# A change to a kernel

A Trainium2 kernel in raw Bass. Each change is traced through the code before it is run; then its result is given, and at the end why.

## The inputs

From the reference program:

~~~python
D_MODEL = 1024
BATCH = 1
SEQ = 256
DEPTH = 2
CHUNK = 64
Q_BLOCK = 128
SPARSE_Q_BLOCK = 64
TOKEN_BLOCK = 128
D_MIX = D_MODEL
DIFF_WIDTH = D_MIX // 2
DSA_WIDTH = D_MIX - DIFF_WIDTH
DIFF_HEAD_DIM = 64
DIFF_V_DIM = 2 * DIFF_HEAD_DIM
DIFF_HEADS = DIFF_WIDTH // DIFF_V_DIM
DSA_HEAD_DIM = 64
DSA_HEADS = DSA_WIDTH // DSA_HEAD_DIM
IDX_HEADS = 4
IDX_DIM = 64
IDX_TOPK_MAX = 256
DIFF_QK_COLS = DIFF_HEADS * 2 * DIFF_HEAD_DIM
DIFF_V_COLS = DIFF_HEADS * DIFF_V_DIM
DSA_COLS = DSA_HEADS * DSA_HEAD_DIM
IDX_Q_COLS = IDX_HEADS * IDX_DIM
IN_WIDTHS = (DIFF_QK_COLS, DIFF_QK_COLS, DIFF_V_COLS, DSA_COLS, DSA_COLS, DSA_COLS, IDX_Q_COLS, IDX_DIM, IDX_HEADS)
V_SEGMENTS = (2, 5)
IN_COLS = sum(IN_WIDTHS)
PEER_HEADS = 8
PEER_N_KEYS = 128
PEER_N_EXPERTS = PEER_N_KEYS * PEER_N_KEYS
PEER_QUERY_DIM = 256
PEER_HALF_DIM = PEER_QUERY_DIM // 2
PEER_TOPK = 16
PLE_DIM = 256
LN_EPS = 1e-5
DEEPNORM_ALPHA = (2 * DEPTH) ** 0.25
DEEPNORM_BETA = (8 * DEPTH) ** -0.25
~~~

The reference program's inputs, by name, type and shape:

~~~text
x: float32 [1, 256, 1024]
p: float32 [2, 1, 256, 256]
ln_in_g: float32 [1024]
ln_in_b: float32 [1024]
w_in: float32 [2, 1024, 3396]
w_out: float32 [2, 1024, 1024]
diff_lambda: float32 [2, 4, 64]
diff_subln_g: float32 [2, 128]
ln1_g: float32 [2, 1024]
ln1_b: float32 [2, 1024]
peer_wq: float32 [2, 1024, 2048]
peer_subkeys: float32 [2, 8, 2, 128, 128]
peer_u: float32 [2, 16384, 1024]
peer_v: float32 [2, 16384, 1024]
ple_wg: float32 [2, 1024, 1024]
ple_bg: float32 [2, 1024]
ple_wp: float32 [2, 256, 1024]
ln2_g: float32 [2, 1024]
ln2_b: float32 [2, 1024]
~~~

## The kernel

This version passes the check below. Parts that the changes do not touch are left out, as marked.

~~~python
from contextlib import ExitStack
import numpy as np
import concourse.bass as bass
from concourse import mybir
F32 = mybir.dt.float32
U32 = mybir.dt.uint32
ALU = mybir.AluOpType
ACT = mybir.ActivationFunctionType
AX = mybir.AxisListType
D = 1024
T = 128
SEQ = 256
TILES = SEQ // T
DEPTH = 2
KC = D // 128
CHUNK = 64
DH = 64
DIFF_HEADS, DSA_HEADS, IDX_HEADS = 4, 8, 4
DV = 128
# ... lines 20 to 22 left out
PK = 16
HALVES = 2 * PH
SLOTS = PH * PK
NEXP = NKEYS * NKEYS
PLE = 256
EPS = 1e-5
ALPHA = (2 * DEPTH) ** 0.25
# ... lines 30 to 35 left out
RUNS = DEPTH * TILES
# ... lines 37 to 39 left out
U_SQ, U_IQ, U_IK, U_V, U_WO, U_WQ = 8, 16, 18, 19, 27, 35
# ... lines 41 to 46 left out
BLOCKS = 4
BT = T // BLOCKS
QUADS = SLOTS // 4
PAIRS = 2 * QUADS
RING = 8
GROUPS = [(0, 1), (1, 1), (2, 2), (4, 2), (6, 2)]
GS = 2 * PK
# ... lines 54 to 59 stand in the diff
        self.keys = T * (self.tile + 1)
        self.key = (stage, n)
MIX = [Run("mix", n) for n in range(RUNS)]
CLOSE = [Run("close", n) for n in range(RUNS)]
def score_banks(run, part):
    name, i = part[:2], int(part[2])
    return [f"{name}{2 * i}", f"{name}{2 * i + 1}"] if i <= run.tile else []
def banks_of(run, part):
# ... lines 68 to 70 left out
        return [f"dpt{i}" for i in range(run.tile + 1)]
    if part in ("spt0", "spt1"):
        per = run.tile + 1
        return [f"spt{per * int(part[3]) + i}" for i in range(per)]
    if part[:2] in ("pq", "ps") or part[:4] == "perm":
# ... lines 76 to 84 stand in the diff
            "mix0a": ["mix0"], "mix1p": ["mix1"], "mix1a": [] if run is MIX[0] else ["mix1"], "gb0": ["gb0", "gb1"], "gb1": ["gb2", "gb3"], "h1T": ["h1T0", "h1T1"],
            "rT": ["rT0", "rT1"], "ple": ["ple0", "ple1"]}.get(part, [])
def units_of(part):
    pairs = {"dq": 0, "dk": 4, "sq": U_SQ, "sk": U_SQ + 4, "dv": U_V, "sv": U_V + 4}
    if part[:2] in pairs and part[2:] in ("0", "1"):
        u = pairs[part[:2]] + 2 * int(part[2])
        return [u, u + 1]
    if part[:3] == "mix" and part != "mix1p":
        u = U_WO + 4 * int(part[3]) + 2 * "ab".index(part[4])
        return [u, u + 1]
    if part[:2] == "pq":
        u = U_WQ + 2 * (GROUPS[int(part[2])][0] + "ab".index(part[3]))
        return [u, u + 1]
    if part in ("g0a", "g0b", "g1a", "g1b"):
        u = 4 * int(part[1]) + 2 * "ab".index(part[2])
        return [u, u + 1]
    return {"idx": [U_IQ, U_IQ + 1, U_IK], "ple": [8, 9], "ps0": [U_SK], "ps3": [U_SK + 1]}.get(part, [])
# ... lines 102 to 137 left out
CLOSE_PLAN = [
    ("crows", None, 0, None), ("rT", 0, 1, None), ("ple", 1, 2, None), ("g0a", 2, None, None), ("g0b", 3, 4, None),
    ("g1a", 4, None, None), ("g1b", 5, 6, None), ("gb0", 6, 7, None), ("gb1", 7, 8, None),
    ("blend0", None, None, 7), ("blend1", None, None, 8), ("n2a", None, 10, 9), ("n2b", None, None, 11),
]
CLOSE_LAST = [
    ("crows", None, 0, None), ("rT", 1, 2, None), ("ple", 3, 4, None), ("g0a", 7, None, None), ("g0b", 9, 10, None),
# ... lines 145 to 157 stand in the diff
             "h1T pq0a ps0 C0a pq1a hx0 ps1 hx1 hx2 hx3").split()
START_DVE = ("embed0 ds0 ix sel0 sel1 wts0 wts1 sel2 sel3 far rms rms2 ss0 merge embed1 n1a n1b A0a B0a C0a C0b perm0").split()
FIRST_PLAN = [
    ("pq2b", 0, 1, None), ("pq3a", 1, None, None), ("ps2", 2, 3, None), ("pq3b", 2, 3, None),
    ("ps3", 4, 5, None), ("pq4a", 4, None, None), ("pq4b", 5, 6, None), ("ps4", 7, 8, None),
# ... lines 163 to 180 left out
    def lay(phase, rows, run, moved=int):
# ... lines 182 to 199 left out
        for phase in range(1, RUNS + 1):
# ... lines 201 to 204 left out
    for phase in range(RUNS + 2):
        for p, part, run in PLAN["PE"][phase]:
# ... lines 207 to 210 left out
def count_uses():
    bank, unit, b, w = {}, {}, 0, 0
    for part, run in pe_order():
# ... lines 214 to 227 left out
        unit[CLOSE[3].key, k] = unit[CLOSE[2].key, k]
    for run in MIX[1::2]:
# ... lines 230 to 232 left out
BANK, UNIT = count_uses()
class Count:
    def __init__(self, sem):
        self.sem, self.n = sem, 0
    def one(self):
        self.n += 1
        return 1
def build(nc, t):
    x_d, out_d, uv_d, wmix_d, wclose_d, prm_d, pT_d, fixed_d = (
        t[k] for k in ("x", "out", "uv", "wmix", "wclose", "prm", "pT", "fixed"))
    ctx = ExitStack()
    with ctx:
        def sb(name, shape, dt=F32):
            return ctx.enter_context(nc.sbuf_tensor(name, shape, dt))
        def sem(name):
            return ctx.enter_context(nc.semaphore(name))
        rows = sb("rows", [128, RING, 2 * D])
# ... lines 250 to 255 left out
        val = sb("val", [128, TILES, D])
        iw = sb("iw", [128, IDX_HEADS])
        h, res, mixed = (sb(n, [128, D]) for n in ("h", "res", "mixed"))
        xT = sb("xT", [128, KC, T])
        sc = sb("sc", [128, 8, SEQ])
        ex = sb("ex", [128, 8, SEQ])
        probsT = sb("probsT", [128, 16, T])
        prm = sb("prm", [PROWS, D])
        selrow = sb("selrow", [PROWS, 4, 128])
        dpar = sb("dpar", [128, 4 * DH + DV])
        pT = sb("pT", [128, 2, 2, T])
        fixed = sb("fixed", [128, FCOLS])
        dg, idg = sb("dg", [128, RING, BT]), sb("idg", [128, 2, 4, BT])
# ... lines 269 to 273 left out
        stats, mv, rstd = sb("stats", [128, 2, 6]), sb("mv", [128, 2]), sb("rstd", [128, 3])
# ... lines 275 to 282 left out
        g_of = sb("g_of", [128, 2, SLOTS])
        dots, gel = sb("dots", [128, RING]), sb("gel", [128, RING])
        acc = ctx.enter_context(nc.psum_tensor("acc", [128, D], F32))
# ... lines 286 to 288 left out
        pT_landed = [sem(f"pT_landed{i}") for i in range(2)]
# ... lines 290 to 294 left out
        row_landed = [sem(f"row_landed{i}") for i in range(RING)]
# ... lines 296 to 301 left out
        ms_ready, rms_ready, left_ready, right_ready = (
            sem(n) for n in ("ms_ready", "rms_ready", "left_ready", "right_ready"))
        var_ready, rstd_ready = sem("var_ready"), sem("rstd_ready")
        best_ready, gexp_ready, chosen_ready, rows_picked = (
            sem(n) for n in ("best_ready", "gexp_ready", "chosen_ready", "rows_picked"))
# ... lines 307 to 312 stand in the diff
        ident = fixed[:, F_ID:F_ID + 128]
        ident_a = fixed[:, F_IDA:F_IDA + 128]
        ident32 = fixed[:, F_ID32:F_ID32 + BT]
# ... lines 316 to 321 stand in the diff
            for phase in range(RUNS + 2):
                todo = PLAN[engine][phase]
                if not 1 <= phase <= RUNS:
                    for _, part, run in todo:
                        part_of(part, run)
                    continue
                for p in range(PAIRS):
# ... lines 329 to 335 stand in the diff
        def taken_at(run, name):
            b, before = BANK[run.key, name]
            return bank_taken[b], before + 1
        def bank_of(run, name):
            b, _ = BANK[run.key, name]
            return banks[b], bank_taken[b]
# ... lines 342 to 347 left out
        for g, (h0, nh) in enumerate(GROUPS):
            closes[U_WQ + 2 * (h0 + nh) - 1] = f"pq{g}"
        closes_c = {3: "gate0", 7: "gate1", 8: "ple0", 9: "ple1"}
        block_done, n_used = {}, 0
        for part, run in pe_order():
            for k in [] if run is CLOSE[3] else units_of(part):
                name = (closes if run.stage == "mix" else closes_c).get(k)
                if name is None:
# ... lines 356 to 362 stand in the diff
            sp.dma_start(rows[:, 0, :], prm_d[P_IN:P_IN + 2, :].rearrange("a d -> (a d)")[None, :].broadcast_to([128, 2 * D])
                         ).then_inc(lnin_landed, 16)
            def load(run, units):
                slot, before, _ = UNIT[run.key, units[0]]
                if before > 0:
                    sp.wait_ge(*block_done[slot, before - 1])
                table, i = (wmix_d, MIX_BLOCKS.index(units)) if run.stage == "mix" else (wclose_d, CLOSE_BLOCKS.index(units))
                w = len(units) * D
                sp.dma_start(place_of(slot)[:, 0:w], table[run.layer, i][:, 0:w]).then_inc(block_landed[slot], 16)
            def load_pT(n):
                if n >= 2:
                    sp.wait_ge(*full_at(CLOSE[n - 2], "ple1"))
                sp.dma_start(pT[:, n % 2].rearrange("p a k -> p (a k)"), pT_d[n]).then_inc(pT_landed[n % 2], 16)
# ... lines 376 to 382 stand in the diff
                if part == "dv1" and run is MIX[0]:
                    sp.dma_start(hx[:, 1, :], x_d[1]).then_inc(x1_landed, 16)
                    sp.dma_start(rows[:, 1, :], prm_d[P_LN1:P_LN1 + 2, :].rearrange("a d -> (a d)")[None, :].broadcast_to([128, 2 * D])
                                 ).then_inc(ln1_landed, 16)
                    load_pT(0)
# ... lines 388 to 409 stand in the diff
                        pool.indirect_dma_start(
                            out=rows[:, slot, :], out_offset=None, in_=uv_d[phase // TILES],
                            in_offset=bass.IndirectOffsetOnAxis(ap=rows_of[:, phase % 2, 4 * q + c:4 * q + c + 1], axis=0),
                        ).then_inc(row_landed[slot], 16)
        @block.scalar
        def _(act):
            A = nc.scalar.activation
            def take(run, name, out, cols=slice(0, 512), func=ACT.Copy, last=True):
                act.wait_ge(*full_at(run, name))
                bk, taken = bank_of(run, name)
                src = bk[:, cols]
                if len(out.shape) == 3:
                    src = src.rearrange("p (c t) -> p c t", c=out.shape[1])
                ins = A(out, src, func)
                if last:
                    ins.then_inc(taken, 1)
                return ins
            def root():
                roots.one()
                act.wait_ge(var_ready, roots.n)
                A(rstd[:, 2:3], rstd[:, 1:2], ACT.Sqrt).then_inc(rstd_ready, 1)
# ... lines 431 to 433 left out
            def all_blocks(buf):
                return buf[:].rearrange("p c t -> p (c t)")
            def gb_half(run, i):
                return flat(sc, 512 * i, 512 * i + 512) if run.stage == "mix" else quarter(probsT, i)
            def chooser(i, row):
                return A(selrow[:, i, :], ident[0:PROWS, row:row + 1].broadcast_to([PROWS, 128]), ACT.Copy)
            def taking(run):
                act.wait_ge(pair_done, PAIRS * (run.n + 1))
                for i in range(2):
                    A(res[:, 512 * i:512 * i + 512], acc[:, 512 * i:512 * i + 512], ACT.Copy).then_inc(acc_taken, 1)
# ... lines 444 to 450 stand in the diff
                        act.wait_ge(ident_landed, 16)
                    chooser(S_PAR, P_PAR + run.layer)
                    chooser(S_G, P_LN1 + 2 * run.layer)
                    chooser(S_B, P_LN1 + 2 * run.layer + 1).then_inc(rows_ready, 1)
# ... lines 455 to 461 left out
                if part == "par":
                    take(run, "par", dpar[:], slice(0, 4 * DH + DV), last=False).then_inc(par_ready, 1)
                    act.wait_ge(par_ready, n + 1)
                    act.sem_inc(taken_at(run, "par")[0], 1)
# ... lines 466 to 510 left out
                if part == "rms":
                    act.wait_ge(ms_ready, n + 1)
                    A(ssq[:, 4:8], ssq[:, 0:4], ACT.Sqrt).then_inc(rms_ready, 1)
                if part in ("gb0", "gb1"):
                    for name in banks_of(run, part):
                        take(run, name, gb_half(run, int(name[2])))
                    if part == "gb1":
                        act.wait_ge(*taken_at(run, "gb2"))
                        act.wait_ge(*taken_at(run, "gb3"))
# ... lines 520 to 525 left out
                if part[:2] in ("pq", "ps"):
                    g = int(part[2])
                    h0, nh = GROUPS[g]
                    lists = probsT if part[:2] == "pq" else keys
                    take(run, part[:3], lists[:, 2 * h0:2 * h0 + 2 * nh, :].rearrange("p c t -> p (c t)"), slice(0, 2 * nh * T))
                if part[0] == "C":
                    g = int(part[1])
# ... lines 533 to 540 stand in the diff
                if part in ("g0b", "g1b"):
                    i = int(part[1])
                    take(run, f"gate{i}", mixed[:, 512 * i:512 * i + 512], func=ACT.Sigmoid)
                if part == "ple" and run.layer:
                    for i in range(2):
                        take(run, f"ple{i}", val[:, run.tile, 512 * i:512 * i + 512])
                if part == "hx":
                    if n:
                        act.wait_ge(dot_ready, 4 * QUADS * n)
# ... lines 550 to 554 left out
                    spread_out(run, int(part[2]))
            def spread_out(run, c):
                for half, name in enumerate(banks_of(run, f"hx{c}")):
                    take(run, name, hx[:, c, 512 * half:512 * half + 512])
                for name in banks_of(run, f"hx{c}"):
# ... lines 560 to 574 stand in the diff
            walk("ACT", part_of, pair_of)
        @block.vector
        def _(dve):
            V = nc.vector
            L = Count(dve_link)
            norms = Count(var_ready)
            gbs = Count(gb_ready)
            def settle(back=0):
                dve.wait_ge(L.sem, L.n - back)
            def half_of(buf, i):
                return buf[:, 512 * i:512 * i + 512]
            def stat(i, src, waits=()):
                for w in waits:
                    dve.wait_ge(*w)
                V.bn_stats(stats[:, i, :], src).then_inc(L.sem, L.one())
            def norm_a(srcs, out, gains, gain_waits):
                settle()
                V.bn_aggr(mv[:], stats[:].rearrange("p a s -> p (a s)")).then_inc(L.sem, L.one())
                settle()
                V.tensor_scalar(rstd[:, 0:1], mv[:, 1:2], EPS, None, ALU.add).then_inc(L.sem, L.one())
                settle()
                V.reciprocal(rstd[:, 1:2], rstd[:, 0:1]).then_inc(var_ready, norms.one())
# ... lines 597 to 601 left out
            def norm_b(out, shifts, done):
                dve.wait_ge(rstd_ready, norms.n)
# ... lines 604 to 609 left out
            gb = probsT[:].rearrange("p a k -> p (a k)")
# ... lines 611 to 632 left out
            def part_of(part, run):
# ... lines 634 to 654 left out
                if part in ("ds0", "ds1") and score_banks(run, part):
                    slope = slopes(DIFF_HEADS)
                    first = 4 * int(part[2])
                    for m, name in enumerate(score_banks(run, part)):
                        bk, taken = bank_of(run, name)
                        dve.wait_ge(*full_at(run, name))
                        for a in range(per):
                            hd = first // 2 + a
                            ins = V.scalar_tensor_tensor(sc[:, 2 * hd + m, 0:nk], distances(run), -slope[hd] / SCALE,
# ... lines 664 to 672 left out
                if part == "ix":
# ... lines 674 to 677 left out
                    for i in range(IDX_HEADS):
# ... lines 679 to 681 left out
                        ins = V.scalar_tensor_tensor(iscore[:, 0:nk], relu[:, nk * i:nk * i + nk], iw[:, j:j + 1],
# ... lines 683 to 713 left out
                if part in ("ss0", "ss1") and score_banks(run, part):
# ... lines 715 to 719 left out
                    for m, name in enumerate(score_banks(run, part)):
                        bk, taken = bank_of(run, name)
                        dve.wait_ge(*full_at(run, name))
                        for a in range(per):
                            hd = first + 2 * a + m
                            ins = V.scalar_tensor_tensor(sc[:, hd, 0:nk], far[:, 0:nk], -slope[hd] / SCALE,
# ... lines 726 to 734 left out
                if part == "rms":
                    dve.wait_ge(*taken_at(run, "dpv"))
                    for hd in range(DIFF_HEADS):
                        cols = mixed[:, DV * hd:DV * hd + DV]
# ... lines 739 to 746 left out
                if part == "rms2":
# ... lines 748 to 750 left out
                    for hd in range(DIFF_HEADS):
                        cols = mixed[:, DV * hd:DV * hd + DV]
                        V.scalar_tensor_tensor(cols, cols, ssq[:, hd:hd + 1], dpar[:, 4 * DH:], ALU.mult, ALU.mult).then_inc(left_ready, 1)
                if part == "merge":
# ... lines 755 to 757 left out
                    bk, taken = bank_of(run, "spv")
# ... lines 759 to 764 left out
                if part in ("n1a", "n1b"):
                    buf = rows[:, 1, :] if n == 0 else flat(sc, 0, 2 * D)
                if part == "n1a":
# ... lines 768 to 774 left out
                    for i in range(2):
                        dve.sem_inc(taken_at(run, f"mix{i}")[0], 1)
# ... lines 777 to 780 left out
                if part[:4] == "perm":
                    g = int(part[4])
                    h0, nh = GROUPS[g]
                    gs = PK * nh
                    bk, taken = bank_of(run, part)
                    dve.wait_ge(*full_at(run, part))
                    src = bk[:, 0:2 * gs].rearrange("p (c w i) -> p w i c", c=BLOCKS, w=2)
                    at = slice(PK * h0, PK * h0 + gs)
                    V.tensor_copy(rows_of[:, n % 2, at].rearrange("p (i c) -> p i c", c=BLOCKS), src[:, 0]).then_inc(rows_picked, 1)
                    V.tensor_copy(g_of[:, n % 2, at].rearrange("p (i c) -> p i c", c=BLOCKS), src[:, 1]).then_inc(taken, 1)
                    dve.wait_ge(*taken_at(run, part))
                if part in ("blend0", "blend1"):
                    i = int(part[5])
                    dve.wait_ge(*taken_at(run, f"gate{i}"))
                    bk, taken = bank_of(run, f"ple{i}")
                    if run.layer:
                        dve.wait_ge(*taken_at(run, f"ple{i}"))
                        V.tensor_tensor(half_of(mixed, i), half_of(mixed, i), half_of(val[:, run.tile, :], i), ALU.mult).then_inc(L.sem, L.one())
                        settle()
                    else:
                        dve.wait_ge(*full_at(run, f"ple{i}"))
                        V.tensor_tensor(half_of(mixed, i), half_of(mixed, i), bk[:], ALU.mult).then_inc(taken, 1)
# ... lines 803 to 817 stand in the diff
            keys = ex[:].rearrange("p a k -> p (a k)").rearrange("p (c k) -> p c k", k=NKEYS)
            cand = sc[:].rearrange("p h (a b) -> p h a b", a=PK)
            def choose(step, g, which, run):
                n = run.n
                h0, nh = GROUPS[g]
                gs = PK * nh
                hd = h0 + "ab".index(which) if step in "AB" else h0
                if step == "A":
                    dve.wait_ge(*taken_at(run, f"ps{g}"))
                    top16([(keys[:, c, :], v16[:, c, :], i16[:, c, :]) for c in (2 * hd, 2 * hd + 1)])
                    V.tensor_copy(i16f[:, 2 * hd:2 * hd + 2, :], i16[:, 2 * hd:2 * hd + 2, :]).then_inc(L.sem, L.one())
                if step == "B":
                    V.tensor_tensor(cand[:, hd], v16[:, 2 * hd, :, None].broadcast_to([128, PK, PK]),
                                    v16[:, 2 * hd + 1, None, :].broadcast_to([128, PK, PK]), ALU.add).then_inc(L.sem, L.one())
# ... lines 832 to 837 left out
                def look_up(c):
# ... lines 839 to 845 left out
                    V.tensor_reduce(sel[:, c, 0:gs], hot, axis=AX.X, op=ALU.add).then_inc(L.sem, L.one())
                    settle()
                if step == "C" and which == "a":
                    V.tensor_tensor(g3, best[:, 0:nh], best[:, 0:nh, 0:1].broadcast_to([128, nh, PK]), ALU.subtract).then_inc(best_ready, 1)
# ... lines 850 to 856 left out
                if step == "C" and which == "b":
# ... lines 858 to 860 left out
                    dve.wait_ge(gexp_ready, len(GROUPS) * n + g + 1)
                    V.tensor_reduce(gsum[:, 0, 0:nh], g3, axis=AX.X, op=ALU.add).then_inc(L.sem, L.one())
                    settle()
                    V.reciprocal(gsum[:, 1, 0:nh], gsum[:, 0, 0:nh]).then_inc(L.sem, L.one())
# ... lines 865 to 879 stand in the diff
                    dve.wait_ge(row_landed[s], 16 * (k // RING + 1))
                    V.tensor_tensor_reduce(out=rows[:, s, 0:D], in0=rows[:, s, 0:D], in1=hx[:, c, :], scale=1.0, scalar=0.0,
                                           op0=ALU.mult, op1=ALU.add, accum_out=dots[:, s:s + 1]).then_inc(dot_ready, 1)
            walk("DVE", part_of, pair_of)
        @block.tensor
        def _(pe):
            MM = nc.tensor.matmul
            def bank(run, name):
                b, before = BANK[run.key, name]
                if before > 0:
                    pe.wait_ge(bank_taken[b], before)
                return banks[b], bank_full[b]
            def opened(run, name):
                b, _ = BANK[run.key, name]
                return banks[b], bank_full[b]
            def unit(run, k):
                slot, before, half = UNIT[run.key, k]
                pe.wait_ge(block_landed[slot], 16 * (before + 1))
                return place_of(slot)[:, D * half:D * half + D]
            def transposes(run, names, src, waits=None):
                for i, name in enumerate(names):
                    if waits is not None:
                        pe.wait_ge(*waits[i])
                    bk, full = bank(run, name)
                    for k in range(4):
                        ins = nc.tensor.transpose(bk[:, T * k:T * k + T], src(4 * i + k), ident)
                    ins.then_inc(full, 1)
            def by_columns(run, name, units, first, last, src):
                bk, full = bank(run, name) if units[0] == first else opened(run, name)
                for k in units:
                    w = unit(run, k)
                    at = k - first
# ... lines 912 to 916 left out
            def by_tokens(run, name, units, first, extra=None, begun=False, waits=()):
                bk, full = bank(run, name) if units[0] == first and not begun else opened(run, name)
                if units[0] == first and extra is not None and not begun:
                    MM(bk[:], extra[0], extra[1], start=True, stop=False)
                for w in waits:
                    pe.wait_ge(*w)
                for k in units:
                    w = unit(run, k)
                    q = k - first
                    for c in range(2):
                        ins = MM(bk[:], xT[:, 2 * q + c, :], w[:, 512 * c:512 * c + 512],
                                 start=(q == 0 and c == 0 and extra is None), stop=(q == 3 and c == 1))
                    ins.then_inc(full if q == 3 else unit_used, 1)
            def part_of(part, run):
# ... lines 931 to 946 left out
                if part == "par":
# ... lines 948 to 950 left out
                    bk, full = bank(run, "par")
# ... lines 952 to 1007 left out
                if part in ("spt0", "spt1"):
# ... lines 1009 to 1011 left out
                    def probs(i):
                        at = 4 * half * (tile + 1) + i
                        return ex[:, at // (tile + 1), T * (at % (tile + 1)):T * (at % (tile + 1)) + T]
                    transposes(run, names, probs)
                if part == "spv":
# ... lines 1017 to 1019 left out
                    bk, full = bank(run, "spv")
# ... lines 1021 to 1025 left out
                if part in ("gb0", "gb1"):
                    pe.wait_ge(rows_ready, n + 1 + max(0, n - 1) if run.stage == "mix" else 3 + 2 * n)
                    for name in banks_of(run, part):
                        i = int(name[2])
                        bk, full = bank(run, name)
# ... lines 1031 to 1039 left out
                if part == "mix1p":
                    bk, _ = bank(run, "mix1")
                    MM(bk[:], ident_a, src[:, 512:D], start=True, stop=False)
                elif part[:3] == "mix":
                    i = int(part[3])
                    waits = [taken_at(run, "mT0" if part[4] == "a" else "mT1")] if i == 0 else []
                    by_tokens(run, f"mix{i}", units_of(part), U_WO + 4 * i, (ident_a, src[:, 512 * i:512 * i + 512]),
                              run is MIX[0] and i == 1, waits)
                if part == "h1T":
                    transposes(run, ["h1T0", "h1T1"], lambda c: h[:, T * c:T * c + T], [(h1_ready, 2 * n + 1), (h1_ready, 2 * n + 2)])
                if part[:2] == "pq":
                    g = int(part[2])
                    h0, nh = GROUPS[g]
                    if part == "pq0a":
                        pe.wait_ge(*taken_at(run, "h1T0"))
                        pe.wait_ge(*taken_at(run, "h1T1"))
                    ins, full = by_columns(run, f"pq{g}", units_of(part), U_WQ + 2 * h0, U_WQ + 2 * (h0 + nh) - 1, xT)
                    if "ab".index(part[3]) == nh - 1:
                        ins.then_inc(full, 1)
                if part[:2] == "ps":
                    g = int(part[2])
                    h0, nh = GROUPS[g]
                    pe.wait_ge(*taken_at(run, f"pq{g}"))
                    bk, full = bank(run, part)
                    w = unit(run, U_SK + h0 // 4)
                    for k in range(2 * nh):
                        at = 2 * (h0 % 4) + k
                        ins = MM(bk[:, T * k:T * k + T], probsT[:, 2 * h0 + k, :], w[:, T * at:T * at + T], start=True, stop=True)
                    ins.then_inc(full, 1)
                if part[:4] == "perm":
                    g = int(part[4])
                    gs = PK * GROUPS[g][1]
                    pe.wait_ge(chosen_ready, len(GROUPS) * n + g + 1)
                    bk, full = bank(run, part)
# ... lines 1074 to 1078 left out
                    ins.then_inc(full, 1)
                if part == "rT":
                    transposes(run, ["rT0", "rT1"], lambda c: res[:, T * c:T * c + T], [(acc_taken, 2 * n + 1), (acc_taken, 2 * n + 2)])
                if part in ("g0a", "g0b", "g1a", "g1b"):
                    i = int(part[1])
                    if part == "g0a":
# ... lines 1085 to 1095 stand in the diff
                        MM(bk[:], ident, fixed[:, 512 * i:512 * i + 512], start=True, stop=True)
                if part == "ple":
                    pe.wait_ge(pT_landed[n % 2], 16 * (n // 2 + 1))
                    for i in range(2):
                        bk, full = bank(run, f"ple{i}")
# ... lines 1101 to 1103 left out
                        ins.then_inc(full, 1)
                if part in ("hx0", "hx1", "hx2", "hx3"):
                    c = int(part[2])
                    pe.wait_ge(h1_ready, 2 * n + 2)
                    pe.wait_ge(fixed_landed, 16)
                    for i, name in enumerate(banks_of(run, part)):
                        bk, full = bank(run, name)
# ... lines 1111 to 1126 stand in the diff
                ins.then_inc(pair_done, 1)
            walk("PE", part_of, pair_of)
def kernel(x, p, ln_in_g, ln_in_b, w_in, w_out, diff_lambda, diff_subln_g, ln1_g, ln1_b, peer_wq, peer_subkeys,
           peer_u, peer_v, ple_wg, ple_bg, ple_wp, ln2_g, ln2_b):
    import concourse.bacc as bacc
# ... lines 1132 to 1145 left out
    for i in range(DEPTH):
# ... lines 1147 to 1149 left out
        cols = np.concatenate([dq, dk, sq, sk, iq, ik, ik], axis=1)
# ... lines 1151 to 1159 left out
    prm = np.zeros((PROWS, D), np.float32)
# ... lines 1161 to 1167 left out
    pT = a(p).reshape(DEPTH, TILES, T, 2, 128).transpose(0, 1, 4, 3, 2).reshape(RUNS, 128, 2 * T)
# ... lines 1169 to 1173 left out
    fixed = np.concatenate([eye, ALPHA * eye, *spread, np.tile(np.eye(BT), (4, 1)), np.tile(np.arange(PK), (128, 1)),
                            np.tile(PK * np.arange(PK), (128, 1)), dist[0:T, 0:T], dist[T:SEQ], *iws], axis=1).astype(np.float32)
    arrays = {"x": a(x).reshape(TILES, T, D), "uv0": uv[0], "uv1": uv[1], "wmix": np.stack(wmix), "wclose": np.stack(wclose),
              "prm": prm, "pT": pT, "fixed": fixed}
    arrays = {k: np.ascontiguousarray(v) for k, v in arrays.items()}
    nc = bacc.Bacc("TRN2", target_bir_lowering=False, num_devices=1)
    t = {k: nc.dram_tensor(k + "_dram", v.shape, F32, kind="ExternalInput").ap() for k, v in arrays.items()}
    t["uv"] = [t["uv0"], t["uv1"]]
# ... lines 1182 to 1185 stand in the diff
~~~

## The check

Each version is built for the chip and then run in the instruction-level simulator with its race detector on. The run must end, and the outputs must be finite and agree with the reference within bounds. A version can fail by a data race, a semaphore race, a deadlock, NaN or inf, wrong values, a read of memory that it has not written, or a refusal by the build. The simulator fills memory that was never written with NaN and refuses most reads of bytes that still belong to an earlier tile.

## Change 1, to the kernel above

~~~diff
--- before.py
+++ after.py
@@ -54,6 +54,12 @@
 P_IN, P_LN1, P_LN2, P_BG, P_PAR, PROWS = 0, 2, 6, 10, 12, 16
 S_PAR, S_G, S_B, S_BG = range(4)
 F_ID, F_IDA, F_SPREAD, F_ID32, F_STEPS, F_DIST, F_IW, FCOLS = 0, 128, 256, 768, 800, 832, 1216, 1280
+LAST_ORDER = (0, 2, 1, 3)
+def gathers_of(phase, p):
+    if phase < RUNS - 1 or p < PAIRS // 2:
+        return [(p // 2, 2 * (p % 2)), (p // 2, 2 * (p % 2) + 1)]
+    c, r = divmod(p - PAIRS // 2, PAIRS // 2 // BLOCKS)
+    return [(QUADS // 2 + 2 * r, LAST_ORDER[c]), (QUADS // 2 + 2 * r + 1, LAST_ORDER[c])]
 class Run:
     def __init__(self, stage, n):
         self.stage, self.n, self.layer, self.tile = stage, n, n // TILES, n % TILES
@@ -76,9 +82,9 @@
         return [] if part[-1] == "b" else [part.rstrip("a")]
     if part[:2] == "hx":
         return [f"hx{part[2]}l", f"hx{part[2]}r"]
-    if part in ("g0a", "g1a"):
-        return [] if run is CLOSE[3] else [f"gate{part[1]}"]
-    return {"T": ["hT0", "hT1"], "par": ["par"], "idx": ["iqk"], "iw": ["iw"], "bias": ["gate0", "gate1"], "warm0": ["warm"],
+    if part[:3] == "zrT" or part[:5] == "zgate" or part[:4] == "zsum":
+        return [part]
+    return {"T": ["hT0", "hT1"], "par": ["par"], "idx": ["iqk"], "iw": ["iw"], "g0a": ["gate0"], "g1a": ["gate1"], "zple": ["zple0", "zple1"], "zgb": ["zgb"], "warm0": ["warm"],
             "ix": ["ix0", "ix1"],
             "dq0": ["dq"], "dk0": ["dk"], "sq0": ["sq"], "sk0": ["sk"],
             "dv0": ["dv"], "sv0": ["sv"], "dpv": ["dpv"], "spv": ["spv"], "mT0": ["mT0"], "mT1": ["mT1"],
@@ -145,13 +151,15 @@
     ("g1a", 11, None, None), ("g1b", 13, 14, None), ("gb0", 15, 16, None), ("gb1", 17, 18, None),
     ("blend0", None, None, 17), ("blend1", None, None, 19), ("n2a", None, 22, 21), ("n2b", None, None, 23),
 ]
-LAST_EARLY = [("ple", 5, 6, None), ("bias", 58, None, None), ("warm0", 60, None, None), ("warm1", 61, None, None),
+def last_close(c, at, step=1):
+    return [(f"ztake{c}", None, at + 1 * step, None), (f"zrT{c}", at + 2 * step, at + 3 * step, None),
+            (f"zgate{c}", at + 4 * step, at + 5 * step, None), (f"zblend{c}", None, None, at + 5 * step),
+            (f"zsum{c}", at + 6 * step, None, None), (f"znorm{c}", None, at + 7 * step, at + 7 * step)]
+LAST_EARLY = [("zple", 5, 6, None), ("zgb", 26, 27, None), ("warm0", 60, None, None), ("warm1", 61, None, None),
               ("warm2", 62, None, None), ("warm3", 63, None, None)]
-LAST_CLOSE = [
-    ("taking", None, 0, None), ("rT", 0, 0, None), ("g0a", 0, None, None), ("g0b", 0, 0, None), ("g1a", 0, None, None), ("g1b", 0, 0, None),
-    ("blend0", None, None, 0), ("stats0", None, None, 0), ("blend1", None, None, 0), ("stats1", None, None, 0),
-    ("n2a", None, 0, 0), ("n2b", None, None, 0),
-]
+for _i in range(BLOCKS - 1):
+    LAST_EARLY += last_close(LAST_ORDER[_i], PAIRS // 2 + PAIRS // 2 // BLOCKS * (_i + 1))
+LAST_CLOSE = last_close(LAST_ORDER[BLOCKS - 1], 0, 0)
 START_PE = ("wake T par idx dq0 dq1 dk0 dk1 iw ds0 ix sq0 sq1 dv0 dv1 dpt sk0 dpv sk1 ss0 sv0 sv1 mT0 mix0a spt0 spt1 mix1p spv mix1a mT1 "
             "mix0b mix1b fill h1T pq0a ps0 pq1a init hx0 ps1 hx1 perm0 pq2a hx2 hx3").split()
 START_ACT = ("embed0 rows T par idx dq1 dk1 iw ix exps0 exps1 sq1 dv1 dpt dpv sk1 rms sexp0 sexp1 sv1 mT0 spt0 spt1 mT1 embed1 n1a "
@@ -307,6 +315,7 @@
         hx_ready, acc_taken, blended = sem("hx_ready"), sem("acc_taken"), sem("blended")
         idg_ready, dot_ready, gelu_done, dg_ready, pair_done = (
             sem(n) for n in ("idg_ready", "dot_ready", "gelu_done", "dg_ready", "pair_done"))
+        zstat_ready = sem("zstat_ready")
         dve_link = sem("dve_link")
         out_stored = sem("out_stored")
         block = ctx.enter_context(nc.Block())
@@ -316,6 +325,8 @@
         def distances(run):
             a = F_DIST + T * run.tile
             return fixed[:, a:a + run.keys]
+        def quarters(buf, c):
+            return buf[:, 256 * c:256 * c + 256]
         def flat(buf, a, b):
             return buf[:].rearrange("p a k -> p (a k)")[:, a:b]
         def walk(engine, part_of, pair_of):
@@ -329,7 +340,7 @@
                     for at, part, run in todo:
                         if at == p:
                             part_of(part, run)
-                    pair_of(phase - 1, p // 2, p % 2)
+                    pair_of(phase - 1, p)
         def full_at(run, name):
             b, before = BANK[run.key, name]
             return bank_full[b], before + 1
@@ -356,7 +367,7 @@
                     n_used += 1
                     block_done[UNIT[run.key, k][0:2]] = (unit_used, n_used)
                 else:
-                    block_done[UNIT[run.key, k][0:2]] = full_at(CLOSE[3] if run is CLOSE[2] else run, name)
+                    block_done[UNIT[run.key, k][0:2]] = full_at(CLOSE[3], "zple1") if run is CLOSE[2] and k >= 8 else full_at(run, name)
         @block.sync
         def _(sp):
             sp.dma_start(res[:], x_d[0]).then_inc(x0_landed, 16)
@@ -376,7 +387,7 @@
             for part, run in pe_order():
                 for units in loads_of(part, run):
                     load(run, units)
-                if part == "ple" and run.n >= 2:
+                if part in ("ple", "zple") and run.n >= 2:
                     load_pT(run.n)
                 if part == "idx" and run is MIX[0]:
                     sp.dma_start(fixed[:, 128:FCOLS], fixed_d[:, 128:FCOLS]).then_inc(fixed_landed, 16)
@@ -388,22 +399,21 @@
                     load_pT(1)
             sp.wait_ge(blended, 2)
             sp.dma_start(out_d[0], h[:]).then_inc(out_stored, 16)
-            for i in range(2):
+            for i, c in enumerate(LAST_ORDER):
                 sp.wait_ge(blended, 3 + i)
-                cols = slice(512 * i, 512 * i + 512)
-                sp.dma_start(out_d[1][:, cols], h[:, cols]).then_inc(out_stored, 16)
-            sp.wait_ge(out_stored, 48)
+                sp.dma_start(out_d[1][:, 256 * c:256 * c + 256], h[:, 256 * c:256 * c + 256]).then_inc(out_stored, 16)
+            sp.wait_ge(out_stored, 16 * (1 + BLOCKS))
         @block.gpsimd
         def _(pool):
             for phase in range(RUNS):
-                for q in range(QUADS):
-                    for g, (h0, nh) in enumerate(GROUPS):
-                        if q == 4 * h0:
-                            pool.wait_ge(rows_picked, len(GROUPS) * phase + g + 1)
-                    for c in range(BLOCKS):
-                        k = 4 * (QUADS * phase + q) + c
+                for p in range(PAIRS):
+                    for j, (q, c) in enumerate(gathers_of(phase, p)):
+                        for g, (h0, nh) in enumerate(GROUPS):
+                            if q == 4 * h0 and c == 0:
+                                pool.wait_ge(rows_picked, len(GROUPS) * phase + g + 1)
+                        k = 2 * (PAIRS * phase + p) + j
                         slot = k % RING
-                        if k >= RING and c % 2 == 0:
+                        if k >= RING and j == 0:
                             pool.wait_ge(pair_done, (k - RING) // 2 + 1)
                         if EXTRA_SLOT <= k < RING:
                             pool.wait_ge(*block_done[WRING + k - EXTRA_SLOT, 0])
@@ -444,7 +454,7 @@
             def part_of(part, run):
                 n, tile = run.n, run.tile
                 cols = slice(tile * T, tile * T + T)
-                if part in ("embed0", "embed1", "n1a", "n2a"):
+                if part in ("embed0", "embed1", "n1a", "n2a") or part[:5] == "znorm":
                     root()
                 if part == "rows":
                     if n == 0:
@@ -533,8 +543,21 @@
                     gs = PK * GROUPS[g][1]
                     act.wait_ge(best_ready, len(GROUPS) * n + g + 1)
                     A(gexp[:, 0:gs], gexp[:, 0:gs], ACT.Exp).then_inc(gexp_ready, 1)
-                if part == "taking":
-                    taking(run)
+                if part[:5] == "ztake":
+                    c = int(part[5])
+                    act.wait_ge(pair_done, PAIRS * (RUNS - 1) + PAIRS // 2 + PAIRS // 2 // BLOCKS * (LAST_ORDER.index(c) + 1))
+                    A(quarters(res, c), quarters(acc, c), ACT.Copy).then_inc(acc_taken, 1)
+                if part[:3] == "zrT":
+                    c = int(part[3])
+                    take(run, part, quarters(all_blocks(xT), c), slice(0, 256))
+                if part[:5] == "zgate":
+                    take(run, part, quarters(mixed, int(part[5])), slice(0, 256), func=ACT.Sigmoid)
+                if part == "zple":
+                    for i in range(2):
+                        take(run, f"zple{i}", val[:, 1, 512 * i:512 * i + 512])
+                if part == "zgb":
+                    act.wait_ge(blended, 2)
+                    take(run, "zgb", all_blocks(probsT)[:, 0:512])
                 if part == "rT":
                     for i in range(2):
                         take(run, f"rT{i}", quarter(xT, i))
@@ -560,15 +583,15 @@
                     act.wait_ge(*taken_at(run, name))
                 act.sem_inc(hx_ready, 1)
             keys = ex[:].rearrange("p a k -> p (a k)").rearrange("p (c k) -> p c k", k=NKEYS)
-            def pair_of(phase, q, pair):
-                Q = QUADS * phase + q
-                s = (4 * Q + 2 * pair) % RING
-                act.wait_ge(dot_ready, 4 * Q + 2 * pair + 2)
+            def pair_of(phase, p):
+                P = PAIRS * phase + p
+                s = 2 * P % RING
+                act.wait_ge(dot_ready, 2 * P + 2)
                 A(gel[:, s:s + 2], dots[:, s:s + 2], ACT.Gelu).then_inc(gelu_done, 1)
-                act.wait_ge(idg_ready, Q + 1)
-                act.wait_ge(gelu_done, 2 * Q + pair + 1)
+                act.wait_ge(idg_ready, P // 2 + 1)
+                act.wait_ge(gelu_done, P + 1)
                 for j in range(2):
-                    A(dg[:, s + j, :], idg[:, Q % 2, 2 * pair + j, :], ACT.Identity, scale=gel[:, s + j:s + j + 1]
+                    A(dg[:, s + j, :], idg[:, P // 2 % 2, 2 * (P % 2) + j, :], ACT.Identity, scale=gel[:, s + j:s + j + 1]
                       ).then_inc(dg_ready, 1)
             act.dma_start(fixed[:, 0:128], fixed_d[:, 0:128]).then_inc(ident_landed, 16)
             act.dma_start(prm[:], prm_d).then_inc(prm_landed, 16)
@@ -803,15 +826,38 @@
                         dve.wait_ge(*taken_at(run, f"ple{i}"))
                     V.tensor_tensor(half_of(res, i), half_of(res, i), half_of(mixed, i), ALU.add).then_inc(L.sem, L.one())
                     settle()
-                if part in ("stats0", "stats1"):
-                    stat(int(part[5]), half_of(res, int(part[5])))
+                if part[:6] == "zblend":
+                    c = int(part[6])
+                    dve.wait_ge(*taken_at(run, f"zgate{c}"))
+                    if c == 0:
+                        dve.wait_ge(*taken_at(run, "zple1"))
+                    V.tensor_tensor(quarters(mixed, c), quarters(mixed, c), quarters(val[:, 1, :], c), ALU.mult).then_inc(L.sem, L.one())
+                    settle()
+                    V.tensor_tensor(quarters(res, c), quarters(res, c), quarters(mixed, c), ALU.add).then_inc(L.sem, L.one())
+                    settle()
+                    V.bn_stats(stats[:, 0, :], quarters(res, c)).then_inc(zstat_ready, 1)
+                if part[:5] == "znorm":
+                    c = int(part[5])
+                    bk, taken = bank_of(run, f"zsum{c}")
+                    dve.wait_ge(*full_at(run, f"zsum{c}"))
+                    V.bn_aggr(mv[:], bk[:, 0:24]).then_inc(taken, 1)
+                    dve.wait_ge(*taken_at(run, f"zsum{c}"))
+                    V.tensor_scalar(rstd[:, 0:1], mv[:, 1:2], EPS, None, ALU.add).then_inc(L.sem, L.one())
+                    settle()
+                    V.reciprocal(rstd[:, 1:2], rstd[:, 0:1]).then_inc(var_ready, norms.one())
+                    if c == 0:
+                        dve.wait_ge(out_stored, 16)
+                        dve.wait_ge(*taken_at(run, "zgb"))
+                    V.scalar_tensor_tensor(quarters(h, c), quarters(res, c), mv[:, 0:1], gb[:, 0:256], ALU.subtract, ALU.mult
+                                           ).then_inc(L.sem, L.one())
+                    settle()
+                    dve.wait_ge(rstd_ready, norms.n)
+                    V.scalar_tensor_tensor(quarters(h, c), quarters(h, c), rstd[:, 2:3], gb[:, 256:512], ALU.mult, ALU.add
+                                           ).then_inc(blended, 1)
                 if part == "n2a":
-                    if run is CLOSE[3]:
-                        dve.wait_ge(out_stored, 16)
-                    else:
-                        gbs.one()
-                        for i in range(2):
-                            stat(i, half_of(res, i))
+                    gbs.one()
+                    for i in range(2):
+                        stat(i, half_of(res, i))
                     norm_a([half_of(res, 0), half_of(res, 1)], h, params(gb, 0), [(gb_ready, gbs.n)])
                 if part == "n2b":
                     norm_b(h, params(gb, D), h_ready if run.layer == 0 else blended)
@@ -865,15 +911,19 @@
                     settle()
                     V.tensor_tensor(chosen[:, 1, 0:gs].rearrange("p (h k) -> p h k", k=PK), g3,
                                     gsum[:, 1, 0:nh, None].broadcast_to([128, nh, PK]), ALU.mult).then_inc(chosen_ready, 1)
-            def pair_of(phase, q, pair):
-                Q = QUADS * phase + q
-                if pair == 0:
-                    if Q >= 2:
-                        dve.wait_ge(dg_ready, 4 * (Q - 1))
-                    V.tensor_tensor(idg[:, Q % 2], ident32[:, None, :].broadcast_to([128, 4, BT]),
-                                    g_of[:, phase % 2, 4 * q:4 * q + 4, None].broadcast_to([128, 4, BT]), ALU.mult).then_inc(idg_ready, 1)
-                for c in range(2 * pair, 2 * pair + 2):
-                    k = 4 * Q + c
+            def pair_of(phase, p):
+                P = PAIRS * phase + p
+                if P % 2 == 0:
+                    if P >= 4:
+                        dve.wait_ge(dg_ready, 2 * P - 4)
+                    q, c = gathers_of(phase, p)[0]
+                    gates = g_of[:, phase % 2, 4 * q:4 * q + 4]
+                    if gathers_of(phase, p)[1][0] != q:
+                        gates = g_of[:, phase % 2, 4 * q:4 * q + 16].rearrange("p (a b) -> p a b", b=4)[:, :, c]
+                    V.tensor_tensor(idg[:, P // 2 % 2], ident32[:, None, :].broadcast_to([128, 4, BT]),
+                                    gates[:, :, None].broadcast_to([128, 4, BT]), ALU.mult).then_inc(idg_ready, 1)
+                for j, (q, c) in enumerate(gathers_of(phase, p)):
+                    k = 2 * P + j
                     s = k % RING
                     if q == 0:
                         dve.wait_ge(hx_ready, BLOCKS * phase + c + 1)
@@ -1085,11 +1135,59 @@
                         pe.wait_ge(*taken_at(run, "rT0"))
                         pe.wait_ge(*taken_at(run, "rT1"))
                         pe.wait_ge(rows_ready, 3 + 2 * min(n, 2))
-                    by_tokens(run, f"gate{i}", units_of(part), 4 * i, (selrow[:, S_BG, :], prm[:, 512 * i:512 * i + 512]), run is CLOSE[3])
-                if part == "bias":
-                    for i in range(2):
-                        bk, _ = bank(run, f"gate{i}")
-                        MM(bk[:], selrow[:, S_BG, :], prm[:, 512 * i:512 * i + 512], start=True, stop=False)
+                    by_tokens(run, f"gate{i}", units_of(part), 4 * i, (selrow[:, S_BG, :], prm[:, 512 * i:512 * i + 512]))
+                if part == "zple":
+                    pe.wait_ge(pT_landed[n % 2], 16 * (n // 2 + 1))
+                    for i in range(2):
+                        bk, full = bank(run, f"zple{i}")
+                        for c in (2 * i, 2 * i + 1):
+                            for k in range(2):
+                                for j in range(4):
+                                    w = unit(run, 8 + j // 2)
+                                    at = 512 * k + 256 * (j % 2)
+                                    ins = MM(bk[BT * j:BT * j + BT, 256 * (c % 2):256 * (c % 2) + 256], pT[:, n % 2, k, BT * c:BT * c + BT],
+                                             w[:, at:at + 256], start=(k == 0), stop=(k == 1), skip_group_check=True)
+                        ins.then_inc(full, 1)
+                if part == "zgb":
+                    bk, full = bank(run, part)
+                    for i in range(2):
+                        for j in range(4):
+                            ins = MM(bk[BT * j:BT * j + BT, 256 * i:256 * i + 256], selrow[:, S_G + i, 0:BT], prm[:, 256 * j:256 * j + 256],
+                                     start=True, stop=True, skip_group_check=True)
+                    ins.then_inc(full, 1)
+                if part[:3] == "zrT":
+                    c = int(part[3])
+                    pe.wait_ge(acc_taken, 2 * (RUNS - 1) + LAST_ORDER.index(c) + 1)
+                    bk, full = bank(run, part)
+                    for k in range(KC):
+                        j = k // 2
+                        rows32 = slice(BT * j, BT * j + BT)
+                        ins = MM(bk[:, BT * k:BT * k + BT], quarters(res, c)[rows32, 128 * (k % 2):128 * (k % 2) + 128], ident[rows32, rows32],
+                                 start=True, stop=True)
+                    ins.then_inc(full, 1)
+                if part[:5] == "zgate":
+                    c = int(part[5])
+                    bk, full = bank(run, part)
+                    for j in range(4):
+                        MM(bk[BT * j:BT * j + BT, 0:256], selrow[:, S_BG, 0:BT], prm[:, 256 * j:256 * j + 256], start=True, stop=False,
+                           skip_group_check=True)
+                    pe.wait_ge(*taken_at(run, f"zrT{c}"))
+                    tokens = quarters(xT[:].rearrange("p a t -> p (a t)"), c)
+                    for k in range(KC):
+                        for j in range(4):
+                            w = unit(run, 4 * (j // 2) + k // 2)
+                            at = 512 * (k % 2) + 256 * (j % 2)
+                            ins = MM(bk[BT * j:BT * j + BT, 0:256], tokens[:, BT * k:BT * k + BT], w[:, at:at + 256],
+                                     start=False, stop=(k == KC - 1), skip_group_check=True)
+                    ins.then_inc(full, 1)
+                if part[:4] == "zsum":
+                    c = int(part[4])
+                    pe.wait_ge(zstat_ready, LAST_ORDER.index(c) + 1)
+                    bk, full = bank(run, part)
+                    for j in range(4):
+                        ins = MM(bk[:, 6 * j:6 * j + 6], fixed[:, F_SPREAD + 128 * j:F_SPREAD + 128 * j + 128], stats[:, 0, :],
+                                 start=True, stop=True)
+                    ins.then_inc(full, 1)
                 if part[:4] == "warm":
                     bk, _ = bank(run, "warm") if part == "warm0" else opened(run, "warm")
                     for i in range(2):
@@ -1111,16 +1209,30 @@
                         MM(bk[:], fixed[:, F_SPREAD + 128 * c:F_SPREAD + 128 * c + 128], h[:, 512 * i:512 * i + 512], start=True, stop=True
                            ).then_inc(full, 1)
                 if part == "init":
-                    for i in range(2):
-                        if n:
-                            pe.wait_ge(acc_taken, 2 * n - 1 + i)
+                    if n:
+                        pe.wait_ge(acc_taken, 2 * n - 1)
+                        pe.wait_ge(acc_taken, 2 * n)
+                    if n == RUNS - 1:
+                        for c in range(BLOCKS):
+                            for j in range(4):
+                                MM(quarters(acc, c)[BT * j:BT * j + BT, :], ident_a[:, BT * c:BT * c + BT], h[:, 256 * j:256 * j + 256],
+                                   start=True, stop=False, skip_group_check=True)
+                        return
+                    for i in range(2):
                         MM(acc[:, 512 * i:512 * i + 512], ident_a, h[:, 512 * i:512 * i + 512], start=True, stop=False,
                            skip_group_check=True)
-            def pair_of(phase, q, pair):
-                Q = QUADS * phase + q
-                pe.wait_ge(dg_ready, 4 * Q + 2 * pair + 2)
-                for c in range(2 * pair, 2 * pair + 2):
-                    s = (4 * Q + c) % RING
+            def pair_of(phase, p):
+                P = PAIRS * phase + p
+                pe.wait_ge(dg_ready, 2 * P + 2)
+                if phase == RUNS - 1 and p in (PAIRS * 3 // 4, PAIRS * 7 // 8):
+                    pe.wait_ge(acc_taken, 2 * (RUNS - 1) + (1 if p == PAIRS * 3 // 4 else 2))
+                for j, (q, c) in enumerate(gathers_of(phase, p)):
+                    s = (2 * P + j) % RING
+                    if phase == RUNS - 1:
+                        for k in range(4):
+                            ins = MM(quarters(acc, c)[BT * k:BT * k + BT, :], dg[:, s, :], rows[:, s, D + 256 * k:D + 256 * k + 256],
+                                     start=False, stop=False, skip_group_check=True)
+                        continue
                     for i in range(2):
                         ins = MM(acc[BT * c:BT * c + BT, 512 * i:512 * i + 512], dg[:, s, :],
                                  rows[:, s, D + 512 * i:D + 512 * i + 512], start=False, stop=False, skip_group_check=True)
@@ -1182,4 +1294,6 @@
     t["out"] = nc.dram_tensor("out_dram", (TILES, T, D), F32, kind="ExternalOutput").ap()
     build(nc, t)
     r = run_bass_kernel_spmd(nc, [{k + "_dram": v for k, v in arrays.items()}], core_ids=[0])
-    return r.results[0]["out_dram"].reshape(1, SEQ, D)
+    out = r.results[0]["out_dram"]
+    last = out[1].reshape(4, BT, BLOCKS, 256).transpose(2, 1, 0, 3).reshape(T, D)
+    return np.concatenate([out[0], last]).reshape(1, SEQ, D)
~~~

### Trace

1. Hunks in order.
- Constants: `LAST_ORDER`, `gathers_of`, a new pairing of (quad, block).
- `banks_of`: banks for `zrT*`, `zgate*`, `zsum*`, `zple0/1`, `zgb`; `bias` goes.
- Plans: `last_close`, positions 41 to 63, then one close after the pairs.
- Semaphore `zstat_ready`; helper `quarters`; `walk` passes `p`.
- `block_done` for CLOSE[2] units with k >= 8.
- SP: pT load on `zple`, four stores, final wait 80.
- Pool: gathers by pair, `rows_picked` waits.
- ACT: `ztake`, `zrT`, `zgate`, `zple`, `zgb`, `pair_of`.
- DVE: `zblend`, `znorm`, n2a, `pair_of`.
- PE: `zple`, `zgb`, `zrT`, `zgate`, `zsum`, `init`, `pair_of` on `acc` (two banks).
- Host: output permutation.

2. Pairing. SLOTS = 128, QUADS = 32, PAIRS = 64. For phase 3, p = 0 gives (0,0),(0,1); p = 31 gives (15,2),(15,3). p = 32 gives (16,0),(17,0); p = 39 gives (30,0),(31,0); p = 40 gives (16,2),(17,2); p = 48 starts block 1; p = 63 gives (30,3),(31,3). Every (q,c) occurs once. Ring slot `(2 * P + j) % RING` agrees on Pool, DVE, ACT and PE. Pool waits `pair_done` at `(k - RING) // 2 + 1`; for p = 4 of phase 0, k = 8 it waits for 1, the pair that used slots 0 and 1. Slot reuse closes.

3. Gates. For even p in the second half, `g_of[..., 4 * q:4 * q + 16]` viewed (4,4) and taken at `[:, :, c]` gives quads q to q+3 of block c. At p = 38, r = 6, q = 28, the slice is 112:128, within 128. Slots `2 * (P % 2) + j` map to quads q, q+1 then q+2, q+3. The idg reuse wait `2 * P - 4` at P = 4 is 4, the dg work of pairs 0 and 1. Closed.

4. Does the earlier need for group 4 hang? The wait `q == 4 * h0 and c == 0` for group 4 (q = 24) now falls at p = 36, formerly at p = 48. If DVE's `perm4` stood after position 36, DVE pair 36 would wait for a row that Pool cannot gather. The place of `perm4` is in a part left out. This stays open and carries no finding.

5. `acc` bank against its reader. Quarters 0 and 1 lie in bank 0, quarters 2 and 3 in bank 1. `ztake0` waits `pair_done` 192+32+8 = 232, pairs 0 to 39 of the phase; PE pairs 40 to 47 write quarter 2, bank 1. At p = 48 PE waits `acc_taken` 7, where three `taking` calls gave 6 and `ztake0` gives the seventh. At p = 56 it waits for 8, which is `ztake2`. `ztake1` reads bank 0 while PE writes quarter 3 in bank 1. `ztake3` waits for 256. No two engines meet in a bank here.

6. Cycle through the plan? For block 1, at = 56: ACT 57 take, PE 58 and ACT 59 transpose, PE 60 and ACT 61 gate, DVE 61 blend, PE 62 sum, ACT and DVE 63 norm. PE at 60 needs dg of pairs up to 59, which ACT has issued before 61. PE 62 needs `zstat_ready` 3 from DVE 61. DVE 63 needs PE 62, and ACT 63 needs `var_ready` from DVE 63, then DVE waits `rstd_ready` from ACT 63. Each wait points backwards. No cycle in the printed entries.

7. `zrT`. `res[rows32, 128 cols]` as stationary with `ident[rows32, rows32]` gives channel 256j + 128(k%2) = 128k on 128 partitions, 32 columns each, ending at column 256. Values are right. The four row positions 0/32/64/96 write one bank across all quadrants. The Trainium skill, on PSUM, says that TensorE writes from different row tiles of one tiling mode into one bank × quadrant collide on silicon. That is a possible fault on the chip; whether the check's detector models two TensorE writes this way is not shown.

8. `zgate`. Four bias products, start=True, fall on quadrants 0 to 3, columns 0:256. Clearing is per bank × quadrant, so no bias clears another. The k loop with start=False adds. Weight unit `4 * (j // 2) + k // 2`, columns `512 * (k % 2) + 256 * (j % 2)`, matches `by_tokens`, where unit q of gate i holds chunks 2q and 2q+1. Closed.

9. `zple`. Block c even finishes k = 0 and 1 for all j before block c odd raises start=True in the same bank. The second start clears bits of finished columns only; nothing adds there later. `zgb` and `zsum` are single products into disjoint columns or quadrants. Closed.

10. Buffers. `zgb` rewrites `probsT` 0:512 after `blended` 2, the n2b of CLOSE[2]. `res`, `mixed` and `xT` quarters come later than that wait on ACT. `znorm0` waits `out_stored` 16 before it writes `h`; stores 2 to 5 start only after `blended` 3 to 6, so 16 is met by the first store alone. The final sum is 80. `stats[:, 0, :]` is rewritten by the next block after `full_at(run, "zsum{c}")`. Closed.

11. Host order. Partition 32j+t, column 256c+x becomes token 32c+t, channel 256j+x through `reshape(4, BT, BLOCKS, 256).transpose(2, 1, 0, 3)`. Right.

12. `init` in phase 3. Is the seed kept? The lines run c = 0 to 3, j = 0 to 3 with `quarters(acc, c)[BT * j:BT * j + BT, :]`, `start=True`. Trip c = 0, j = 0: bank 0, quadrant 0, columns 0:256, bits set. Trip c = 1, j = 0: bank 0, quadrant 0, columns 256:512, start=True again. The Trainium skill, on PSUM, states that such a matmul clears the bits of the whole 2 KiB bank on the quadrants it writes, data untouched, then sets bits only on its own columns. So after c = 1 the bits of quarter 0 are clear in all four quadrants. Trips c = 2 and 3 do the same to quarter 2 in bank 1.

13. What follows. PE pair p = 0 takes (0,0): `MM(quarters(acc, 0)[...], dg, rows, start=False)`. Bits of quarter 0 are clear, so it overwrites ALPHA·h1 and sets the bits. Quad 1 then adds. Block 1 at p = 0 finds its bits set and adds onto its seed. Block 2 at p = 1 overwrites, block 3 adds. The old form seeded 512 columns per start, a full bank, so no second start met the same bank × quadrant. `skip_group_check=True` is on these calls, so that check does not speak for them.

14. Size. `ztake0` and `ztake2` copy expert sums without ALPHA·h1, with ALPHA = 4^0.25 ≈ 1.41 and h1 a layer-norm output of order one. Tokens 0 to 31 and 64 to 95 of tile 1 lose their residual before the gate and the last norm. The values stay finite: the overwrite leaves written data, and the norm has EPS.

15. Weighing. The lost seed is certain on every schedule, with all waits satisfied. The row-tile collision in `zrT` and the unseen place of `perm4` are possible only; either, if the check sees it, would show earlier. The forecast is finite, wrong output for half the tokens of the second tile.

Verdict before the run: it gives wrong values (chance of passing: 7 in 100).

### Result

The version failed with a data race.

~~~text
PsumBankConflict: PSUM bank conflict (core 0): PE WRITE(bank5) and the earlier PE WRITE(bank5) both use PSUM bank 7, partitions 0-31, and nothing orders them: the earlier instruction is PE instruction #3321 and engine PE is only synchronized with PE instructions through #3303. PSUM collision: two Tensor Engine matmuls from different row tiles (stationary operands at SBUF partitions 0 and 32, tiling mode 32x128) write the same PSUM bank quadrant (partitions 0-127 and 0-127) without ordering. The PE array runs different row tiles of one tiling mode concurrently; on trn2 this is NRT error 1004 (PSUM_COLLISION) at 4 or more fp32 columns per matmul and silently wrong sums at 1-2 columns.
Prior Instruction I-12314 :  PE Matmult out=[dt.float32@bank5_set+32:[[512, 128], [1, 32]]] in=[dt.float32@fixed_set:[[1280, 32], [1, 32]], dt.float32@res_set+128:[[1024, 32], [1, 128]]] start_tensor_calc=True stop_tensor_calc=True tile_size=(32, 128) tile_position=(0, 0) 
Current Instruction I-12315 :  PE Matmult out=[dt.float32@bank5_set+64:[[512, 128], [1, 32]]] in=[dt.float32@fixed_set+40992:[[1280, 32], [1, 32]], dt.float32@res_set+32768:[[1024, 32], [1, 128]]] start_tensor_calc=True stop_tensor_calc=True tile_size=(32, 128) tile_position=(32, 0) 
~~~

## Trying a fix

Step 7 found it: `zrT0` products with `res` rows at partitions 0 and 32 write one bank (I-12314, I-12315; PSUM bank 7). A repair needs one row tile; full-height operands supply it. The seed loss of steps 12 and 13 is mended in `init` too.

~~~diff
--- before.py
+++ after.py
@@ -1162,6 +1162,5 @@
                     for k in range(KC):
                         j = k // 2
-                        rows32 = slice(BT * j, BT * j + BT)
-                        ins = MM(bk[:, BT * k:BT * k + BT], quarters(res, c)[rows32, 128 * (k % 2):128 * (k % 2) + 128], ident[rows32, rows32],
+                        ins = MM(bk[:, BT * k:BT * k + BT], quarters(res, c)[:, 128 * (k % 2):128 * (k % 2) + 128], ident[:, BT * j:BT * j + BT],
                                  start=True, stop=True)
                     ins.then_inc(full, 1)
@@ -1217,5 +1216,5 @@
                             for j in range(4):
                                 MM(quarters(acc, c)[BT * j:BT * j + BT, :], ident_a[:, BT * c:BT * c + BT], h[:, 256 * j:256 * j + 256],
-                                   start=True, stop=False, skip_group_check=True)
+                                   start=(c % 2 == 0), stop=False, skip_group_check=True)
                         return
                     for i in range(2):
~~~

Every `zrT` product now spans all 128 partitions, and the 32 identity columns still pick rows 32j to 32j+31, so the values stay. In `init`, c = 0 and 2 clear each quadrant's bank bits; c = 1 and 3 find clear bits, overwrite and set them, so all four seeds survive. No wait or bank changes. The risk left is a later fault in the close, such as the bank count after `warm`, whose lines are left out. Chance of passing: 82 in 100.

The patched version passed the check.

The run confirms that the patched version builds, ends and agrees with the reference; it was not run on a chip. The patch cures the collision with no added wait. It gives up only the 32-row form of the `zrT` products; the close by quarters and the order of the gathers stay. The `zrT` and `init` hunks ran together, so neither is proven alone. One row tile is not the only repair, as the text before the run has it: a PSUM bank for each row tile, or a semaphore wait between products of different row tiles, would remove the collision too.

## Why change 1 failed

The deciding rule is in the Trainium skill's page on PSUM: TensorE writes from different row tiles of one mode into one bank × quadrant collide, even at disjoint columns. Before the change, `rT` transposed slices of `res` with all 128 rows, so one row position served the bank.

A chip would be harmed as well: the page measured error 1004 at 4 or more fp32 columns per matmul, and here there are 32.

For the seed, each old `start=True` covered 512 columns, a whole bank.

The trace in hindsight. Step 7 found the cause: "The four row positions 0/32/64/96 write one bank across all quadrants." It then left open whether the detector models it, and step 15 ranked the collision below the lost seed as "possible only". That ranking was the error. Consecutive products in one loop with no wait are as certain as the seed, and the check counts this conflict as a data race. A conflict is met in flight, while wrong values show only when outputs are compared.

Steps 12 to 14, the seed cleared by `start=True` on odd c, name a real second fault by the zero-region rule. The patched version does not have it. The wrong values themselves never showed in a run, since the collision ended the first one.

Step 4's question about `perm4` ended in no hang: the patched version leaves the gather order alone and runs to its end.

To carry over. When a product is split into matmuls whose operands start at different multiples of 32 partitions, compare the row tile and the output bank × quadrant of every pair that no wait orders, neighbours or not; disjoint columns and queue order do not separate different row tiles of one tiling mode. Rank such an unordered pair ahead of a wrong value that appears only at the final comparison.
